# A change to a kernel

A Trainium2 kernel in Tile. Each change is traced through the code before it is run; then its result is given, and at the end why.

## The inputs

From the reference program:

~~~python
D_MODEL = 1024
BATCH = 1
SEQ = 512
DEPTH = 1
HEAD_DIM = 64
DIFF_HEADS = 8
DIFF_VDIM = 2 * HEAD_DIM
NSA_HEADS = 16
NSA_GROUPS = 4
NSA_HPG = NSA_HEADS // NSA_GROUPS
CMP_BLOCK = 32
CMP_STRIDE = 16
CMP_HIDDEN = 256
SEL_BLOCK = 64
SEL_TOP = 16
WINDOW = 512
FORCED_SCORE = 1e4
D_FF = 4 * D_MODEL
ROPE_THETA = 10000.0
EPS = 1e-6
Q_BLOCK = 128
DIFF_QK = DIFF_HEADS * 2 * HEAD_DIM
DIFF_V = DIFF_HEADS * DIFF_VDIM
NSA_Q = NSA_HEADS * HEAD_DIM
NSA_KV = NSA_GROUPS * HEAD_DIM
NSA_GATE = NSA_HEADS * 3
MERGE_GATE = 2 * D_MODEL
COLUMN_SPLITS = (DIFF_QK, DIFF_QK, DIFF_V, NSA_Q, NSA_KV, NSA_KV, NSA_KV, NSA_KV, NSA_KV, NSA_KV, NSA_GATE, MERGE_GATE)
D_IN = DIFF_QK * 2 + DIFF_V + NSA_Q + 6 * NSA_KV + NSA_GATE + MERGE_GATE
DEPTH_2 = 2
N_HEADS_A = D_MODEL // HEAD_DIM
WIDTH_A = N_HEADS_A * HEAD_DIM
N_Q_HEADS_B = D_MODEL // HEAD_DIM
N_KV_HEADS_B = 4
GROUP_B = N_Q_HEADS_B // N_KV_HEADS_B
WIDTH_B = N_Q_HEADS_B * HEAD_DIM
WINDOW_2 = 128
def setup_inputs(seed=0):
    out = dict(first_inputs(seed))
    for name, value in second_inputs(seed + 1).items():
        if name != "x":
            out[name + "_2"] = value
    return out
def setup_inputs(seed=0):
    import zlib
    import numpy as np
    out = dict(_drawn_inputs(seed))
    spreads = {}
    factors = {'ln_mix_g': 3.172,
     'diff_q_norm_g': 5.131,
     'diff_k_norm_g': 6.444,
     'diff_lambda_q1': 8.0,
     'diff_lambda_k2': 3.293,
     'diff_subln_g': 5.649,
     'nsa_q_norm_g': 8.0,
     'nsa_k_norm_g': 8.0,
     'cmp_pos_k': 8.0,
     'cmp_pos_v': 3.539,
     'ln_mlp_g': 3.121,
     'norm_a_g_2': 8.0,
     'b_forget_2': 8.0,
     'qnorm_a_g_2': 8.0,
     'knorm_a_g_2': 8.0,
     'kv_norm_g_2': 8.0,
     'knorm_b_g_2': 8.0,
     'norm_b_g_2': 8.0,
     'qnorm_b_g_2': 8.0,
     'sinks_2': 55.136}
    for name, (base, spread) in spreads.items():
        noise = np.random.default_rng([zlib.crc32(name.encode()), seed]).standard_normal(out[name].shape)
        drawn = base * np.exp(spread * noise) if base else spread * noise
        out[name] = __import__('jax').numpy.asarray(drawn.astype(out[name].dtype))
    for name, factor in factors.items():
        out[name] = (out[name] * factor).astype(out[name].dtype)
    return out
~~~

## The kernel

This version passes the check below. Parts that the changes do not touch are left out, as marked.

~~~python
import math
from contextlib import ExitStack
import numpy as np
import concourse.bass as bass
import concourse.tile as tile
from concourse import mybir
from concourse._compat import with_exitstack
F32 = mybir.dt.float32
F32R = mybir.dt.float32r
I32 = mybir.dt.int32
AF = mybir.ActivationFunctionType
ALU = mybir.AluOpType
AX = mybir.AxisListType
P = 128
S = 512
D = 1024
NT = 4
EPS = 1e-6
BIG = 1e30
def _const_layout():
    off, cur = {}, 0
    for name, n in (("ident", 128), ("mc", 512), ("mcmp", 128), ("cos", 128), ("sin", 128),
                    ("cosc", 32), ("sinc", 32), ("ms", 256), ("invf", 8), ("u", 512)):
        off[name] = (cur, n)
        cur += n
    return off, cur
# ... lines 27 to 29 left out
    def put(name, a):
        o, w = off[name]
        c[:, o:o + w] = np.asarray(a, np.float32).reshape(P, w)
    p = np.arange(P)
    k = np.arange(P)
    tri = np.where(k[None, :] > p[:, None], np.float32(BIG), np.float32(0))
    put("ident", np.eye(P))
    put("mc", np.concatenate([np.zeros((P, 384)), tri], 1))
    put("ms", np.concatenate([np.where(k[None, :] > p[:, None], 0, np.float32(BIG)), tri], 1))
    half = 32
    inv = np.power(np.float32(10000.0), -np.arange(half, dtype=np.float32) / np.float32(half)).astype(np.float32)
    pos = (np.arange(NT)[None, :] * P + p[:, None]).astype(np.float32)
    ang = (pos[:, :, None] * inv).astype(np.float32).astype(np.float64)
    put("cos", np.cos(ang))
    put("sin", np.sin(ang))
    cen = ((p % 32) * 16 + 15.5).astype(np.float32)
    ang = (cen[:, None] * inv).astype(np.float32).astype(np.float64)
    put("cosc", np.cos(ang))
    put("sinc", np.sin(ang))
    n_ = np.arange(32)
    ok = (n_ * 16 + 31 <= pos[:, :, None]) & (n_ < 31)
    put("mcmp", np.where(ok, 0, np.float32(BIG)))
    inv2 = np.power(np.float32(500000.0), -np.arange(0, 16, 2, dtype=np.float32) / np.float32(16)).astype(np.float32)
    put("invf", np.broadcast_to(inv2, (P, 8)))
    put("u", np.concatenate([(p[:, None] <= k[None, :]).astype(np.float32), np.ones((P, 384))], 1))
    return c
def two_pi_parts(n=7, bits=8):
    from fractions import Fraction
    pi = Fraction(314159265358979323846264338327950288419716939937510582097494, 10 ** 59)
    rest, out = 2 * pi, []
    for _ in range(n):
        e = math.floor(math.log2(float(rest)))
        q = Fraction(2) ** (e - bits + 1)
        v = (rest // q) * q
        out.append(float(v))
        rest -= v
    return out
TCKW = dict(schedule_with_timeline_sim=True)
class Pipe:
    def __init__(self):
        self.units = []
    def push(self, *stages):
        self.units.append(stages)
        n = len(self.units) - 1
        for k in range(max(0, n - 5), n + 1):
            if n - k < len(self.units[k]) and self.units[k][n - k] is not None:
                self.units[k][n - k]()
class Net:
    def __init__(self, ctx, tc, a, cst, out):
        self.tc, self.nc, self.a, self.out = tc, tc.nc, a, out
        nc = self.nc
        psum = bass.MemoryType.PSUM
        self.cp = ctx.enter_context(tc.tile_pool(name="cp", bufs=1))
        self.sp = ctx.enter_context(tc.tile_pool(name="sp", bufs=1))
        self.pp = ctx.enter_context(tc.tile_pool(name="pp", bufs=1, space=psum))
        self.dp = ctx.enter_context(tc.tile_pool(name="dp", bufs=1, space=bass.MemoryType.DRAM))
        self.n = 0
        self.wn = self.en = 0
        self.cst_dram = cst
        self.c_off, _ = _const_layout()
        w = self.c_off["cos"][0]
        ct = self.cp.tile([P, w], F32, name="consts")
        nc.scalar.dma_start(ct, cst[:, :w])
        self.c = {k: ct[:, o:o + n] for k, (o, n) in self.c_off.items() if o < w}
        self.ident = self.c["ident"]
        self.mhalf = self.cp.tile([P, 16], F32, name="mhalf")
        nc.gpsimd.memset(self.mhalf, -0.5)
    BUFS = dict(fa=4, yb=4, v8=2, q4=3, wh=4, wr=2, xk=4, pc=1, T3=2, T2=3, T1=3, T0=3, E1=2, p0=1, p1=2, st=4, sg=3,
                nw=4, oy=3, tab=4, sm=6, sa=12, sb=8, sd=16)
    POOL = (1, 2)
    PBUFS = dict(dn=3, s=2, tp=2, pv=1)
    def t(self, tag, shape, dt=F32):
        self.n += 1
        return self.sp.tile(shape, dt, tag=tag, name=f"{tag}_{self.n}", bufs=self.BUFS[tag])
    def ps(self, tag, shape):
        self.n += 1
        return self.pp.tile(shape, F32, tag=tag, name=f"ps{tag}_{self.n}", bufs=self.PBUFS[tag])
    def const(self, tag, first, last):
        o, (p, n) = self.c_off[first][0], self.c_off[last]
        v = self.t(tag, [P, p + n - o])
        self.nc.scalar.dma_start(v, self.cst_dram[:, o:p + n])
        return {k: v[:, a - o:a - o + m] for k, (a, m) in self.c_off.items() if o <= a <= p}
    def dram(self, name, shape):
        return self.dp.tile(shape, F32, name=name)
    def sm(self, n, dt=F32, tag="sd"):
        return self.t("sm" if n > 16 else tag, [P, n], dt)
    def vec(self, name, ap):
        n = ap.shape[-1]
        v = self.sm(n)
        self.nc.sync.dma_start(v, ap.partition_broadcast(P))
        return v
    def split(self, hi, lo, x, eng=None):
        self.nc.scalar.copy(hi, x)
        (eng or self.nc.vector).tensor_sub(lo, x, hi.bitcast(F32))
    def split_scaled(self, hi, lo, x, s):
        self.nc.scalar.mul(hi, x, s)
        self.nc.vector.scalar_tensor_tensor(lo, x, s, hi.bitcast(F32), op0=ALU.mult, op1=ALU.subtract)
    def weights(self, w, nk, cols, gain=None, k0=0):
        nc = self.nc
        n = sum(c[1] for c in cols)
        per = 4 if n <= 256 else 3
        res = []
        for k in range(0, nk, per):
            m = min(per, nk - k)
            raw = self.t("wr", [P, m, n])
            o = 0
            for c0, cn in cols:
                nc.sync.dma_start(
                    raw[:, :, o:o + cn],
                    w[(k0 + k) * P:(k0 + k + m) * P, c0:c0 + cn].rearrange("(c p) n -> p c n", p=P))
                o += cn
            step = 2 if n <= 256 else 1
            for i0 in range(0, m, step):
                i1 = min(i0 + step, m)
                u = self.t("wh", [P, 2, i1 - i0, n], F32R)
                hi, lo, r = u[:, 0], u[:, 1], raw[:, i0:i1]
                if gain is not None:
                    for i in range(i1 - i0):
                        g = gain[:, k0 + k + i0 + i:k0 + k + i0 + i + 1]
                        nc.gpsimd.tensor_scalar(r[:, i], r[:, i], g, 1.0, op0=ALU.mult, op1=ALU.mult)
                self.wn += 1
                self.split(hi, lo, r, nc.gpsimd if self.wn % self.POOL[1] < self.POOL[0] else None)
                res.append([(hi[:, i], lo[:, i]) for i in range(i1 - i0)])
        return res
    def mm3(self, ps, left, right, start, stop):
        nc = self.nc
        (lh, ll), (rh, rl) = left, right
        nc.tensor.matmul(ps, lh, rh, start=start, stop=False)
        nc.tensor.matmul(ps, lh, rl, start=False, stop=False)
        nc.tensor.matmul(ps, ll, rh, start=False, stop=stop)
    def dense_tok(self, x, w, n, evac, single=False):
        nk = sum(len(u) for u in w)
        cut = lambda v, t: tuple(a[:, t * P:(t + 1) * P] for a in v)
        if single:
            for t in range(NT):
                ps = self.ps("dn", [P, 1, n])
                k = 0
                for u in w:
                    for wk in u:
                        self.mm3(ps[:, 0], cut(x[k], t), wk, k == 0, k == nk - 1)
                        k += 1
                evac(ps, t, 1)
            return
        per = 2 if n <= 256 else 1
        pss = [self.ps("dn" if i < 3 else "s", [P, per, n]) for i in range(NT // per)]
        k0 = 0
        for u in w:
            last = k0 + len(u) == nk
            for t in range(NT):
                for i, wk in enumerate(u):
                    self.mm3(pss[t // per][:, t % per], cut(x[k0 + i], t), wk, k0 + i == 0 and t % per == 0,
                             last and i == len(u) - 1 and t % per == per - 1)
                if last and t % per == per - 1:
                    evac(pss[t // per], t - per + 1, per)
            k0 += len(u)
    def dense_feat(self, x, w, m, evac, halves=False):
        nk = sum(len(u) for u in w)
        cut = lambda v, j: tuple(a[:, j * P:(j + 1) * P] for a in v)
        pss = [self.ps("dn", [P, S]) for _ in range(m)]
        if halves:
            for h in range(2):
                for j in range(m):
                    k = 0
                    for u in w:
                        for wk in u:
                            self.mm3(pss[j][:, h * 256:(h + 1) * 256], cut(wk, j),
                                     tuple(v[:, h * 256:(h + 1) * 256] for v in x[k]), k == 0, k == nk - 1)
                            k += 1
                    if h == 1:
                        evac(j, pss[j])
            return
        k0 = 0
        for u in w:
            last = k0 + len(u) == nk
            for j in range(m):
                for i, wk in enumerate(u):
                    self.mm3(pss[j], cut(wk, j), x[k0 + i], k0 + i == 0, last and i == len(u) - 1)
                if last:
                    evac(j, pss[j])
            k0 += len(u)
    def rstd(self, ss, n, w, eps=None, tag="sd"):
        nc = self.nc
        v = self.sm(w, tag=tag)
        if eps is None:
            nc.gpsimd.tensor_scalar(v, ss, 1.0 / n, EPS, op0=ALU.mult, op1=ALU.add)
        else:
            nc.vector.scalar_tensor_tensor(v, ss, 1.0 / n, eps, op0=ALU.mult, op1=ALU.add)
        r = self.sm(w, tag=tag)
        nc.gpsimd.tensor_tensor(r, v, self.mhalf[:, :w], op=ALU.pow)
        return r
    def feat_tiles(self, tag):
        tl = [[self.t(tag, [P, 4, S], F32R) for _ in range(2)] for _ in range(2)]
        return tl, [(tl[0][k // 4][:, k % 4, :], tl[1][k // 4][:, k % 4, :]) for k in range(8)]
    def sumsq(self, x, acc):
        j = self.t("nw", [P, 512])
        n = x.shape[-1]
        self.nc.scalar.activation(j[:, :n], x, AF.Square, accum_out=acc)
    def norm_tile(self, tl, t, x, ss, g, tag="nw"):
        nc = self.nc
        r = self.rstd(ss, D, 1)
        for h in range(2):
            y = self.t(tag, [P, 512])
            xs = x[:, h * 512:(h + 1) * 512]
            if g is None:
                nc.vector.tensor_scalar(y, xs, r, None, op0=ALU.mult)
            else:
                nc.vector.scalar_tensor_tensor(y, xs, r, g[:, h * 512:(h + 1) * 512], op0=ALU.mult, op1=ALU.mult)
            ps = self.ps("tp", [P, 4, P])
            for c in range(4):
                nc.tensor.transpose(ps[:, c], y[:, c * P:(c + 1) * P], self.ident)
            self.split(tl[0][h][:, :, t * P:(t + 1) * P], tl[1][h][:, :, t * P:(t + 1) * P], ps)
    def gain_row(self, ap):
        g = self.t("p0", [P, D])
        self.nc.sync.dma_start(g, ap.partition_broadcast(P))
        return g
    def rope_tab(self, gvec, scale, cos, sin, nt):
        nc = self.nc
        tab = self.t("tab" if nt > 1 else "st", [P, 2, nt, 64])
        g = self.sm(64)
        nc.gpsimd.tensor_scalar(g, gvec, scale, None, op0=ALU.mult)
        gn = self.sm(64)
        nc.gpsimd.tensor_scalar(gn, gvec, -scale, None, op0=ALU.mult)
        cos = cos.rearrange("p (t d) -> p t d", d=32)
        sin = sin.rearrange("p (t d) -> p t d", d=32)
        b = lambda v: v.unsqueeze(1).to_broadcast([P, nt, 32])
        nc.gpsimd.tensor_tensor(tab[:, 0, :, 0:32], cos, b(g[:, 0:32]), op=ALU.mult)
        nc.gpsimd.tensor_tensor(tab[:, 0, :, 32:64], cos, b(g[:, 32:64]), op=ALU.mult)
        nc.gpsimd.tensor_tensor(tab[:, 1, :, 0:32], sin, b(gn[:, 32:64]), op=ALU.mult)
        nc.gpsimd.tensor_tensor(tab[:, 1, :, 32:64], sin, b(g[:, 0:32]), op=ALU.mult)
        return tab
    def head_norm(self, ps, nh):
        nc = self.nc
        v = ps.rearrange("p (h d) -> p h d", d=64)
        sq = self.t("nw", [P, nh, 64])
        nc.scalar.activation(sq.rearrange("p h d -> p (h d)"), ps, AF.Square)
        ss = self.sm(nh)
        nc.vector.tensor_reduce(ss, sq, axis=AX.X, op=ALU.add)
        return v, self.rstd(ss, 64, nh), sq
# ... lines 268 to 284 left out
    def q_stacks(self, src, gain=None, tag="st"):
        nc = self.nc
        ps = self.ps("tp", [P, S])
# ... lines 288 to 290 left out
        for h in range(2):
            st = self.t(tag, [P, S], F32R)
            a, b = slice(64 * h, 64 * h + 64), slice(64 - 64 * h, 128 - 64 * h)
            if gain is None:
                nc.scalar.copy(st[a], ps[a])
                nc.vector.tensor_sub(st[b], ps[a], st[a].bitcast(F32))
            else:
                nc.scalar.mul(st[a], ps[a], gain[a])
                nc.vector.scalar_tensor_tensor(st[b], ps[a], gain[a], st[a].bitcast(F32),
# ... lines 300 to 304 left out
        ps = self.ps("tp", [P, S])
# ... lines 306 to 315 left out
    def etile(self, t):
        return self.t(f"T{t}", [P, P * (t + 1)])
    def etiles(self, alt=False):
        self.en += 1
        tag = "E1" if alt and self.en % 2 else "T3"
        return [self.etile(t) for t in range(3)] + [self.t(tag, [P, S])]
    def score_tile(self, t, q, k, e, st, extra=None):
# ... lines 323 to 325 left out
        ps = self.ps("s", [P, S])
        qt = q[:, t * P:(t + 1) * P]
        nc.tensor.matmul(ps[:, :n], qt, kh[:, :n], start=True, stop=False)
        nc.tensor.matmul(ps[:, :n], qt, kl[:, :n], start=False, stop=(extra is None))
        if extra is not None:
            fq, fk = extra
            nc.tensor.matmul(ps[:, :n], fq[:, t * P:(t + 1) * P], fk[:, :n], start=False, stop=True)
        nc.vector.tensor_tensor_reduce(e, ps[:, :n], self.c["mc"][:, S - n:], 1.0, 3e38,
                                       ALU.add, ALU.min, st[:, t:t + 1])
        nc.scalar.activation(e, e, AF.Exp, bias=st[:, t:t + 1], scale=-1.0, accum_out=st[:, 4 + t:5 + t])
    def scores(self, q, k, e, st, extra=None):
        for t in range(NT - 1, -1, -1):
            self.score_tile(t, q, k, e[t], st, extra)
    def scale_rows(self, e, r):
        for t in range(NT):
            self.nc.gpsimd.tensor_scalar(e[t], e[t], r[:, t:t + 1], 1.0, op0=ALU.mult, op1=ALU.mult)
    def p_transposed(self, e):
        nc = self.nc
        res = []
        for js in ((0,), (1,), (2, 3)):
# ... lines 346 to 349 left out
            for j in js:
                at.append((o, (4 - j) * P))
                for t in range(j, NT):
                    nc.tensor.transpose(ps[:, o:o + P], e[t][:, j * P:(j + 1) * P], self.ident)
                    o += P
            pt = self.t("p0" if js == (0,) else "p1", [P, 2, n], F32R)
            self.split(pt[:, 0], pt[:, 1], ps[:, :n])
            res += [(pt[:, 0, a:a + w], pt[:, 1, a:a + w]) for a, w in at]
        return res
    def pv(self, ov, pt, vs, start, stop):
        nc = self.nc
        for j in range(NT):
            for i in range(2):
                nc.tensor.matmul(ov[:, j * P:], vs(j), pt[j][i], start=(start and j == 0 and i == 0),
                                 stop=(stop and j == NT - 1 and i == 1))
    def o_merge(self, y, ov, h):
        nc = self.nc
        a, b = slice(64 * h, 64 * h + 64), slice(64 - 64 * h, 128 - 64 * h)
        nc.scalar.copy(y[a], ov[b])
        nc.vector.tensor_add(y[a], y[a], ov[a])
    def recip_rows(self, st, gate=None, extra=None):
        nc = self.nc
        r = self.sm(4, tag="sa")
        nc.vector.reciprocal(r, st[:, 4:8])
        if gate is not None:
            nc.vector.tensor_tensor(r, r, gate, op=ALU.mult)
        return r
    def load_x(self, gain):
        x = self.a["x"]
        xs = []
        for i in range(2):
            xt = self.t("v8", [P, 2, D])
            for j in range(2):
                self.nc.sync.dma_start(xt[:, j], x[0, (2 * i + j) * P:(2 * i + j + 1) * P, :])
                xs.append(xt[:, j])
                if i + j == 0:
                    g = self.gain_row(gain)
        return xs, g
    def norm_all(self, xs, g):
        tl, x = self.feat_tiles("fa")
        ss = []
        for t in range(NT):
            ss.append(self.sm(1))
            self.nc.scalar.activation(self.t("xk", [P, D]), xs[t], AF.Square, accum_out=ss[t])
        for t in range(NT):
            self.norm_tile(tl, t, xs[t], ss[t], g, tag="st")
        return x
    def sigm2(self, ps):
        th = self.t("nw", [P, S])
        self.nc.scalar.activation(th, ps, AF.Tanh, scale=0.5)
        return th
    def diff_setup(self):
# ... lines 402 to 413 left out
        nl = self.cp.tile([P, 1], F32, name="neglam")
# ... lines 415 to 417 left out
        sg = self.cp.tile([P, 1], F32, name="subln")
# ... lines 419 to 421 left out
    def diff_inproj(self, p):
# ... lines 423 to 425 left out
        def part(i, c0):
            qk[i] = self.t("q4", [P, NT, 256])
            wt = self.weights(w, 8, [(c0 + 256 * p, 256)])
            self.dense_tok(self.h, wt, 256, lambda ps, t0, nt: self.qk_rope(
                ps, self.dtab[i], t0, nt, qk[i][:, t0:t0 + nt]))
        def part_v():
# ... lines 432 to 434 left out
            if p == 0:
                self.ng = ng = self.cp.tile([P, NT, 48], F32, name="ng")
                cols.append((5632, 48))
            wt = self.weights(w, 8, cols)
            def ev(ps, t0, nt):
                if p == 0:
                    v = ng[:, t0:t0 + nt]
                    nc.scalar.activation(v, ps[:, :, 256:304], AF.Tanh, scale=0.5)
                    nc.gpsimd.tensor_scalar(v, v, 0.5, 0.5, op0=ALU.mult, op1=ALU.add)
                self.split(vs[:, t0:t0 + nt, :, 0, :], vs[:, t0:t0 + nt, :, 1, :],
                           ps[:, :, 0:256].rearrange("p t (h e) -> p t h e", e=128))
            self.dense_tok(self.h, wt, sum(c[1] for c in cols), ev)
        return qk, r, (lambda: part(1, 1024), lambda: part(0, 0), part_v)
    def diff_unit(self, qk, vs, hh, dst):
        nc = self.nc
        w = {}
        def stacks():
            w["q"] = self.q_stacks(lambda t: qk[0][:, t, hh * 128:(hh + 1) * 128])
            w["k"] = self.k_stacks(lambda t: qk[1][:, t, hh * 128:(hh + 1) * 128])
# ... lines 454 to 466 left out
        def values():
            pt = self.p_transposed(w["e"])
            o = self.t("oy", [P, NT, 128])
            for tp in range(2):
                po = self.ps("pv", [P, 2, 2, 128])
                for i in range(2):
                    t = tp * 2 + i
                    dst_ps = po[:, i].rearrange("p c e -> p (c e)")
                    for j in range(t + 1):
                        rhs = vs["v"][:, j, hh].rearrange("p c e -> p (c e)")
                        for part in range(2):
                            nc.tensor.matmul(dst_ps, pt[j][part][:, (t - j) * P:(t - j + 1) * P], rhs,
                                             start=(j == 0 and part == 0), stop=(j == t and part == 1))
                osl = o[:, tp * 2:tp * 2 + 2]
                nc.scalar.copy(osl, po[:, :, 0])
# ... lines 482 to 492 left out
        def finish():
            ps = self.ps("tp", [P, S])
            for t in range(NT):
                nc.tensor.transpose(ps[:, t * P:(t + 1) * P], w["o"][:, t], self.ident)
            hi, lo = dst()
            self.split_scaled(hi, lo, ps, self.subln)
        return stacks, softmax, values, finish
    def y_store(self, tag, small=()):
        tiles = {}
        def get(k):
            if k in small:
                if k not in tiles:
                    tiles[k] = self.t("xk", [P, 1, 2, S], F32R)
                v = tiles[k][:, 0]
            else:
                if k // 2 * 2 not in tiles:
                    tiles[k // 2 * 2] = self.t(tag, [P, 2, 2, S], F32R)
                v = tiles[k // 2 * 2][:, k % 2]
            return v[:, 0], v[:, 1]
        return get
    def nsa_cmp_in(self, i):
        nc = self.nc
        if i == 0:
            self.kcvc = self.dram("kcvc", [S, 512])
        kc = self.kcvc
        wt = self.weights(self.a["w_in"][0], 8, [(4096 + 256 * i, 256)])
        def ev(ps, t0, nt):
            s = self.t("nw", [P, nt, 256])
            nc.scalar.copy(s, ps)
            nc.sync.dma_start(
                kc[t0 * P:(t0 + nt) * P, 256 * i:256 * i + 256].rearrange("(t p) n -> p t n", p=P), s)
        self.dense_tok(self.h, wt, 256, ev)
    def nsa_setup(self):
        self.nk = [self.t("q4", [P, NT, 2, 2, 64]) for _ in range(2)]
        self.nvs = []
    def nsa_k(self, i):
        wt = self.weights(self.a["w_in"][0], 8, [((4608, 5120)[i], 256)])
        self.dense_tok(self.h, wt, 256, lambda ps, t0, nt: self.qk_rope(
            ps, self.ntab[1 + i], t0, nt, [v[:, t0:t0 + nt, :, i] for v in self.nk]))
    def nsa_v(self, i):
        self.nvs.append(self.v_inproj(self.a["w_in"][0], (4864, 5376)[i]))
    def v_inproj(self, w, c0, gain=None, x=None):
        vs = self.t("v8", [P, NT, 4, 2, 64], F32R)
        wt = self.weights(w, 8, [(c0, 256)], gain=gain)
        self.dense_tok(x or self.h, wt, 256, lambda ps, t0, nt: self.split(
            vs[:, t0:t0 + nt, :, 0, :], vs[:, t0:t0 + nt, :, 1, :],
            ps.rearrange("p t (h e) -> p t h e", e=64)))
        return vs
    def compress(self, i, pos, w1, w2):
        nc = self.nc
        kbs = []
        for half in range(2):
            kb = self.t("xk", [P, 16, 64])
            nc.gpsimd.memset(kb, 0.0)
            for g in range(4):
                src = self.kcvc[16 * half:, 256 * i + g * 64:256 * i + g * 64 + 64]
                nc.sync.dma_start(kb[g * 32:g * 32 + 31],
                                  bass.AP(src.tensor, src.offset, [[16 * 512, 31], [512, 16], [1, 64]]))
            kbs.append(kb.rearrange("p l d -> p (l d)"))
        pn = self.t("sg", [P, 128])
        nc.sync.dma_start(pn[:16], pos.rearrange("(a b) d -> a (b d)", b=2))
        pp = self.ps("tp", [P, S])
        nc.tensor.transpose(pp[:, :16], pn[:16], self.ident[:16, :16])
        pT = self.sm(16)
        nc.scalar.copy(pT, pp[:, :16])
        ps = self.ps("pv", [P, 256])
        for b in range(4):
            wt = self.weights(w1, 4, [(0, 256)], k0=4 * b)
            tp = self.ps("tp", [P, 4, P])
            for c in range(4):
                k = (b * 4 + c) % 8
                nc.tensor.transpose(tp[:, c], kbs[b // 2][:, k * P:(k + 1) * P], self.ident)
            y = self.t("sg", [P, 4, P])
            nc.vector.tensor_tensor(y, tp, pT[:, b * 4:b * 4 + 4].unsqueeze(2).to_broadcast([P, 4, P]), op=ALU.add)
            bt = self.t(("p0", "pc")[b % 2], [P, 2, 4, P], F32R)
            self.split(bt[:, 0], bt[:, 1], y)
            for c in range(4):
                self.mm3(ps, (bt[:, 0, c], bt[:, 1, c]), wt[c // 2][c % 2], b == 0 and c == 0, b == 3 and c == 3)
            if b % 2 == 0:
                yield
        u = self.t("sg", [P, 256])
        nc.scalar.activation(u, ps, AF.Square)
        nc.vector.tensor_scalar(u, u, 0.044715, 1.0, op0=ALU.mult, op1=ALU.add)
        nc.vector.tensor_tensor(u, u, ps, op=ALU.mult)
        nc.scalar.activation(u, u, AF.Tanh, scale=math.sqrt(2.0 / math.pi))
        nc.vector.scalar_tensor_tensor(u, u, 1.0, ps, op0=ALU.add, op1=ALU.mult)
        nc.vector.tensor_scalar(u, u, 0.5, None, op0=ALU.mult)
        yield u, w2
    def compress_hidden(self, uw):
        nc = self.nc
        u, w2 = uw
        tp = self.ps("tp", [P, 2, P])
        for c in range(2):
            nc.tensor.transpose(tp[:, c], u[:, c * P:(c + 1) * P], self.ident)
        w2r = self.t("sg", [P, 2, 64])
        nc.sync.dma_start(w2r, w2.rearrange("(c p) d -> p c d", p=P))
        w2s = self.t("sg", [P, 2, 2, 64], F32R)
        self.split(w2s[:, 0], w2s[:, 1], w2r)
        return tp, w2s
    def compress_k(self, uw):
        nc = self.nc
        tp, w2s = self.compress_hidden(uw)
        hs = self.t("sg", [P, 2, 2, P], F32R)
        self.split(hs[:, 0], hs[:, 1], tp)
        ps = self.ps("s", [P, 64])
        for k in range(2):
            self.mm3(ps, (hs[:, 0, k], hs[:, 1, k]), (w2s[:, 0, k], w2s[:, 1, k]), k == 0, k == 1)
        y = self.t("sg", [P, 4, 64])
        nc.scalar.copy(y[:, 0], ps)
        ss = self.sm(1)
        nc.scalar.activation(y[:, 1], y[:, 0], AF.Square, accum_out=ss)
        r = self.rstd(ss, 64, 1)
        nc.vector.tensor_scalar(y[:, 0], y[:, 0], r, None, op0=ALU.mult)
        tab = self.ntabc
        nc.vector.tensor_tensor(y[:, 2, 0:32], y[:, 0, 32:64], tab[:, 1, 0, 0:32], op=ALU.mult)
        nc.vector.tensor_tensor(y[:, 2, 32:64], y[:, 0, 0:32], tab[:, 1, 0, 32:64], op=ALU.mult)
        nc.vector.tensor_tensor(y[:, 0], y[:, 0], tab[:, 0, 0], op=ALU.mult)
        nc.vector.tensor_tensor(y[:, 0], y[:, 0], y[:, 2], op=ALU.add)
        return y[:, 0]
    def compress_k_stack(self, y):
        nc = self.nc
        kps = self.ps("tp", [P, P])
        nc.tensor.transpose(kps[:64], y, self.ident)
        kc = self.cp.tile([P, 2, P], F32R, name="kcmp")
        self.split(kc[:64, 0], kc[:64, 1], kps[:64])
        nc.sync.dma_start(kc[64:].bitcast(F32), kc[:64].bitcast(F32))
        self.kcmp = kc
    def compress_v(self, uw):
        tp, w2s = self.compress_hidden(uw)
        vc = self.t("tab", [P, 4, 2, 64], F32R)
        ps = self.ps("s", [P, 4, 64])
        hv = tp.rearrange("p c (g n) -> p c g n", n=32)
        hr = [self.t("xk", [P, 2, 4, 4, 32], F32R) for _ in range(2)]
        for c in range(2):
            src = hv[:, c].unsqueeze(2).to_broadcast([P, 4, 4, 32])
            self.split(hr[0][:, c], hr[1][:, c], src)
        for g in range(4):
            for k in range(2):
                self.mm3(ps[:, g], tuple(v[:, k, g].rearrange("p a b -> p (a b)") for v in hr),
                         (w2s[:, 0, k], w2s[:, 1, k]), k == 0, k == 1)
        self.split(vc[:, :, 0], vc[:, :, 1], ps)
        self.vcmp = vc
    def nsa_q(self, g):
        nq = self.t("q4", [P, NT, 256])
        wt = self.weights(self.a["w_in"][0], 8, [(3072 + 256 * g, 256)])
        self.dense_tok(self.h, wt, 256, lambda ps, t0, nt: self.qk_rope(
            ps, self.ntab[0], t0, nt, nq[:, t0:t0 + nt]))
        return nq
    def nsa_group(self, g, nq, ystore):
# ... lines 642 to 644 left out
        def queries(p):
            w["q"][2 * p:2 * p + 2] = self.q_stacks(lambda t: nq[g][:, t, p * 128:(p + 1) * 128], tag=("st", "sg")[p])
        def keys():
            w["k"] = self.k_stacks(lambda t: self.nk[g // 2][:, t, g % 2].rearrange("p b d -> p (b d)"))
            queries(0)
# ... lines 650 to 675 left out
        def cmp_probs():
            tp = self.ps("tp", [P, S])
            for t in range(NT):
                nc.tensor.transpose(tp[:, t * P:(t + 1) * P], w["t"][:, t].rearrange("p h n -> p (h n)"), self.ident)
            pc = self.t("pc", [P, 2, S], F32R)
            self.split(pc[:, 0], pc[:, 1], tp)
            w["p"] = pc
        def unit(hh, b):
            def softmax():
                e, st = self.etiles(True), self.sm(8, tag="sa")
                self.scores(w["q"][hh], w["k"][b], e, st)
                self.scale_rows(e, self.recip_rows(st, gate=gv[:, :, 4 * g + hh, 1 + b]))
                w[hh, b] = e
            def values():
# ... lines 690 to 695 left out
                ov = w["o"]
                self.pv(ov, pt, lambda j: self.nvs[b][:, j, g].rearrange("p c d -> p (c d)"), b == 0, False)
                if b == 0:
                    return
                rows = slice(32 * hh, 32 * hh + 32)
                vcg = self.vcmp[rows, g].rearrange("p c d -> p (c d)")
                for i in range(2):
                    nc.tensor.matmul(ov, vcg, w["p"][rows, i], start=False, stop=(i == 1))
                self.o_merge(w["y"], ov, h)
                if h == 1:
# ... lines 706 to 709 left out
    def block1_mix(self):
# ... lines 711 to 721 left out
        def diff(p, hh):
            qk, vs, _ = pairs[p]
            pipe.push(*self.diff_unit(qk, vs, hh, lambda: yd(2 * p + hh)))
# ... lines 725 to 733 left out
        pd = self.dram("pdiff", [8, P, S])
        ths = [self.dram("gate0", [8, P, S]), self.dram("gate1", [8, P, S])]
        def proj_diff(c):
            ydl = [yd(k) for k in range(8)]
            wp = self.weights(a["w_proj_diff"][0], 8, [(256 * c, 256)])
            def ev_p(j, ps):
                s = self.t("nw", [P, S])
                nc.scalar.copy(s, ps)
                nc.sync.dma_start(pd[2 * c + j], s)
            self.dense_feat(ydl, wp, 2, ev_p)
        def gate(i, c):
            wg = self.weights(a["w_in"][0], 8, [(5680 + 1024 * i + 256 * c, 256)])
            self.dense_feat(self.h, wg, 2, lambda j, ps: nc.sync.dma_start(ths[i][2 * c + j], self.sigm2(ps)))
        diff(3, 0)
        self.nsa_cmp_in(0)
        diff(3, 1)
        self.nsa_setup()
        cst = self.const("tab", "cos", "sinc")
        cos, sin = cst["cos"], cst["sin"]
        gk = lambda i: self.vec(f"nkg{i}", a["nsa_k_norm_g"][0, i])
        self.ntab = [self.rope_tab(self.vec("nqg", a["nsa_q_norm_g"][0]), -0.125, cos, sin, NT),
                     self.rope_tab(gk(1), 1.0, cos, sin, NT),
                     self.rope_tab(gk(2), 1.0, cos, sin, NT)]
        self.ntabc = self.rope_tab(gk(0), 1.0, cst["cosc"], cst["sinc"], 1)
        self.nsa_cmp_in(1)
        pipe.push()
        self.nsa_k(0)
        pipe.push()
        self.nsa_v(0)
        pipe.push()
        nq = self.nsa_q(0)
        ck = self.compress(0, a["cmp_pos_k"][0], a["cmp_k_w1"][0], a["cmp_k_w2"][0])
        cv = self.compress(1, a["cmp_pos_v"][0], a["cmp_v_w1"][0], a["cmp_v_w2"][0])
        next(ck)
        self.nsa_k(1)
        next(ck)
        self.nsa_v(1)
        uk = next(ck)
        next(cv)
        gate(0, 0)
        y = self.compress_k(uk)
        next(cv)
        uv = next(cv)
        self.compress_k_stack(y)
        gate(1, 0)
        self.compress_v(uv)
        yn = self.y_store("yb")
        nqs = [nq]
        groups = [self.nsa_group(g, nqs, yn) for g in range(4)]
        for f in groups[0][:3]:
            f()
        nqs.append(self.nsa_q(1))
        groups[0][3]()
        last = None
        fill = {}
        for c, n in enumerate((0, 1, 2, 4)):
            fill[n] = [lambda c=c: proj_diff(c)]
        fill[6] = [lambda: nqs.append(self.nsa_q(2))]
        fill[14] = [lambda: nqs.append(self.nsa_q(3))]
        for k, n in enumerate((9, 12, 17, 20, 24, 28)):
            fill[n] = [lambda k=k: gate(k % 2, 1 + k // 2)]
        for n in range(32):
            g, i = n // 8, n % 8
            softmax, values = groups[g][4][i]
            softmax()
            if last is not None:
                last()
            last = values
            if g < 3 and i in (4, 5, 7):
                groups[g + 1][(4, 5, 7).index(i)]()
            if g > 0 and i == 0:
                groups[g][3]()
            for f in fill.get(n, ()):
                f()
        last()
        tl, mt = self.feat_tiles("fa")
        ynl = [yn(k) for k in range(8)]
        for c in range(4):
            wp = self.weights(a["w_proj_nsa"][0], 8, [(256 * c, 256)])
            def ev(j, ps):
                k = 2 * c + j
                th = [self.t("nw", [P, S]) for _ in range(2)]
                for i in range(2):
                    nc.sync.dma_start(th[i], ths[i][k])
                pr = self.t("nw", [P, S])
                nc.sync.dma_start(pr, pd[k])
                nc.vector.scalar_tensor_tensor(pr, th[0], 1.0, pr, op0=ALU.add, op1=ALU.mult)
                nc.vector.scalar_tensor_tensor(th[1], th[1], 1.0, ps, op0=ALU.add, op1=ALU.mult)
                th = th[1]
                nc.vector.tensor_tensor(th, th, pr, op=ALU.add)
                self.split_scaled(mt[k][0], mt[k][1], th, 0.5)
            self.dense_feat(ynl, wp, 2, ev)
        return mt
    def out_res(self, mt, w, res_src, evac_last, tags=("v8", "v8"), cut=8):
        nc = self.nc
        r = {}
        def part(k0, k1):
            if k0 == 0:
                r["x"] = x = []
                for tag in tags:
                    for _ in range(1 if tag == "v8" else 2):
                        xt = self.t(tag, [P, 2 if tag == "v8" else 1, D])
                        for j in range(xt.shape[1]):
                            nc.sync.dma_start(xt[:, j], res_src(len(x)))
                            x.append((xt, j))
                r["ss"] = self.sm(16)
            ss = r["ss"]
            xl = [mt(k) for k in range(k0, k1)]
            for c in range(4):
                wt = self.weights(w, k1 - k0, [(256 * c, 256)], k0=k0)
                def ev(ps, t0, nt):
                    cols = slice(256 * c, 256 * c + 256)
                    xt, j = r["x"][t0]
                    if xt.shape[1] == nt or nt == 1:
                        nc.vector.tensor_add(xt[:, j:j + nt, cols], xt[:, j:j + nt, cols], ps)
                    else:
                        for i in range(nt):
                            v = r["x"][t0 + i][0][:, 0, cols]
                            nc.vector.tensor_add(v, v, ps[:, i])
                    if k1 < 8:
                        return
                    for i in range(nt):
                        t = t0 + i
                        xt, j = r["x"][t]
                        if evac_last is None:
                            nc.sync.dma_start(self.out[0, t * P:(t + 1) * P, cols], xt[:, j, cols])
                            continue
                        self.sumsq(xt[:, j, cols], ss[:, t * 4 + c:t * 4 + c + 1])
                        if c == 3:
                            s1 = self.sm(1)
                            nc.vector.tensor_reduce(s1, ss[:, t * 4:t * 4 + 4], axis=AX.X, op=ALU.add)
                            evac_last(t, xt[:, j], s1)
                self.dense_tok(xl, wt, 256, ev, single=(c == 3 and k1 == 8))
            return r["x"]
        if cut == 8:
            return part(0, 8)
        return lambda: part(0, cut), lambda: part(cut, 8)
    def mlp(self, h, xt, evac_last):
        nc, a = self.nc, self.a
        ss = self.sm(16)
        for qt in range(4):
            act = self.y_store("fa", range(4, 8) if qt % 2 == 0 else range(4))
            for c in range(4):
                wt = self.weights(a["w_mlp_up"][0], 8, [(1024 * qt + 256 * c, 256)])
                def ev(j, ps):
                    hi, lo = act(2 * c + j)
                    r = self.t("nw", [P, S])
                    nc.scalar.activation(r, ps, AF.Relu)
                    nc.vector.tensor_tensor(r, r, ps, op=ALU.mult)
                    self.wn += 1
                    self.split(hi, lo, r, self.nc.gpsimd if self.wn % self.POOL[1] < self.POOL[0] else None)
                self.dense_feat(h, wt, 2, ev, halves=(qt == 0 and c == 0))
            al = [act(k) for k in range(8)]
            for c in range(4):
                wt = self.weights(a["w_mlp_down"][0], 8, [(256 * c, 256)], k0=8 * qt)
                def ev(ps, t0, nt):
                    xv, j = xt[t0]
# ... lines 891 to 894 left out
                    for i in range(nt):
                        t = t0 + i
                        self.sumsq(x[:, i], ss[:, t * 4 + c:t * 4 + c + 1])
                        if c == 3:
                            s1 = self.sm(1)
                            nc.vector.tensor_reduce(s1, ss[:, t * 4:t * 4 + 4], axis=AX.X, op=ALU.add)
                            evac_last(t, xt[t][0][:, xt[t][1]], s1)
                self.dense_tok(al, wt, 256, ev, single=(qt == 3 and c == 3))
    def fox_inproj(self, gi, fl):
        nc, a = self.nc, self.a
        w = a["w_in_a_2"][0]
        qk, r = [None, None], {}
        def part(i, c0):
            qk[i] = self.t("q4", [P, NT, 256])
            cols = [(c0 + 256 * gi, 256)]
            f = gi == 0 and i == 1
            if f:
                cols.append((3072, 16))
            def ev(ps, t0, nt):
                if f:
                    nc.vector.tensor_tensor(fl[:, t0], ps[:, 0, 256:272], self.bf, op=ALU.add)
                if nt == 1:
                    src = ps[:, 0, 0:256]
                else:
                    src = ps.rearrange("p t n -> p (t n)")
                v, r, sq = self.head_norm(src, nt * 4)
                nc.vector.tensor_tensor(qk[i][:, t0:t0 + nt].rearrange("p t (h d) -> p (t h) d", d=64), v,
                                        r.unsqueeze(2).to_broadcast([P, nt * 4, 64]), op=ALU.mult)
            wt = self.weights(w, 8, cols)
            self.dense_tok(self.h, wt, sum(c[1] for c in cols), ev)
        def part_v():
            r["v"] = self.v_inproj(w, 2048 + 256 * gi)
        return qk, r, (lambda: part(1, 1024), lambda: part(0, 0), part_v)
    def fox_decay(self, fl):
# ... lines 929 to 931 left out
        W = 64
# ... lines 933 to 947 left out
        ps = self.ps("tp", [P, S])
# ... lines 949 to 969 left out
    def fox_units(self, gi, qk, vs, sg, ystore):
        nc = self.nc
        w = {}
        def unit(hh):
            p, h = hh // 2, hh % 2
            def stacks():
                if hh == 0:
                    fq = self.t("tab", [P, S], F32R)
                    fk = self.t("tab", [P, S], F32R)
                    for b in range(4):
                        nc.sync.dma_start(fq[32 * b:32 * b + 6].bitcast(F32), self.foxq[4 * gi + b])
                        nc.sync.dma_start(fk[32 * b:32 * b + 6].bitcast(F32), self.foxk[4 * gi + b])
                    w["f"] = fq, fk
                w["q", p] = self.q_stacks(lambda t: qk[0][:, t, p * 128:(p + 1) * 128], gain=self.gqk)
                w["k", p] = self.k_stacks(lambda t: qk[1][:, t, p * 128:(p + 1) * 128])
            def softmax():
                e, st = self.etiles(True), self.sm(8, tag="sa")
                fq, fk = w["f"]
                rows = slice(32 * hh, 32 * hh + 6)
                self.scores(w["q", p][h], w["k", p][h], e, st, extra=(fq[rows], fk[rows]))
                self.scale_rows(e, self.recip_rows(st))
                w["e", hh] = e
            def values():
                if h == 0:
                    w["y"] = self.t("oy", [P, S])
                y = w["y"]
                pt = self.p_transposed(w["e", hh])
                ov = self.ps("pv", [P, S])
                self.pv(ov, pt, lambda j: vs["v"][:, j, hh].rearrange("p c d -> p (c d)"), True, True)
                self.o_merge(y, ov, h)
                if h == 1:
                    nc.vector.tensor_tensor(y, y, sg[p], op=ALU.mult)
                    hi, lo = ystore(2 * gi + p)
                    self.split_scaled(hi, lo, y, 0.5)
            return (stacks if h == 0 else None), softmax, values
        return [unit(hh) for hh in range(4)]
    def gate_chunks(self, x, w, c0, res, gain=None):
        nc = self.nc
        wt = self.weights(w, 8, [(c0, 256)], gain=gain)
        def ev(j, ps):
            g = self.t("sg", [P, S])
            nc.scalar.activation(g, ps, AF.Tanh, scale=0.5)
            nc.vector.scalar_tensor_tensor(g, g, 1.0, ps, op0=ALU.add, op1=ALU.mult)
            res.append(g)
        self.dense_feat(x, wt, 2, ev)
    def fox(self, res_src, evac_last):
        nc, a = self.nc, self.a
        self.bf = self.vec("bforget", a["b_forget_2"][0])
        gq = self.cp.tile([P, 2], F32, name="foxg")
# ... lines 1019 to 1021 left out
        gqk = self.cp.tile([P, 1], F32, name="foxgqk")
        nc.vector.scalar_tensor_tensor(gqk, gq[:, 0:1], -0.125, gq[:, 1:2], op0=ALU.mult, op1=ALU.mult)
        self.gqk = gqk
        fl = self.cp.tile([P, NT, 16], F32, name="fl")
# ... lines 1026 to 1039 left out
        for g in range(4):
            gate(g)
            k, q, v = ins[g + 1][2] if g < 3 else (None, None, None)
            pipe.push(*units[4 * g])
            if k:
# ... lines 1045 to 1057 left out
    def rope2_setup(self):
# ... lines 1059 to 1063 left out
        W = 32
# ... lines 1065 to 1113 left out
    def swa_setup(self):
        nc, a = self.nc, self.a
        self.c.update(self.const("tab", "ms", "invf"))
        self.rope2_setup()
        self.sink = self.vec("sinks", a["sinks_2"][0])
        self.nsink = self.cp.tile([P, 16], F32, name="nsink")
        nc.vector.tensor_scalar(self.nsink, self.sink, -1.0, None, op0=ALU.mult)
        gk = self.cp.tile([P, 8], F32, name="gkv")
        nc.sync.dma_start(gk, a["kv_norm_g_2"].rearrange("(c p) -> p c", p=P))
        gb = self.cp.tile([P, 8], F32, name="gb")
        nc.sync.dma_start(gb, a["norm_b_g_2"][0].rearrange("(c p) -> p c", p=P))
        self.gkv, self.gb = gk, gb
    def swa_units(self, gi, q, kv, sg, ystore):
# ... lines 1127 to 1129 left out
        def unit(hh):
            p, h = hh // 2, hh % 2
            hd = 4 * gi + hh
            def stacks():
                if hh == 0 and gi % 2 == 0:
                    self.swk = self.k_stacks(lambda t: kk[:, t, gi * 64:gi * 64 + 128])
                if hh == 0:
                    w["k"] = self.swk[gi % 2]
                w["q", p] = self.q_stacks(lambda t: q[0][:, t, p * 128:(p + 1) * 128])
            def softmax():
# ... lines 1140 to 1143 left out
                for t in range(NT):
# ... lines 1145 to 1147 left out
                    qt = w["q", p][h][:, t * P:(t + 1) * P]
                    nc.tensor.matmul(ps[:, :n], qt, kh[:, k0:k0 + n], start=True, stop=False)
                    nc.tensor.matmul(ps[:, :n], qt, kl[:, k0:k0 + n], start=False, stop=True)
                    nc.vector.tensor_tensor_reduce(e[t], ps[:, :n], self.c["ms"][:, 256 - n:], 1.0,
                                                   self.nsink[:, hd:hd + 1], ALU.add, ALU.min, st[:, t:t + 1])
# ... lines 1153 to 1161 left out
            def values():
# ... lines 1163 to 1167 left out
                for js in ((0, 1), (2, 3)):
                    n = sum(2 if j < 3 else 1 for j in js) * P
                    ps = self.ps("tp", [P, S])
                    o = 0
                    at = []
                    for j in js:
                        m = 0
                        for t in (j, j + 1):
                            if t < NT:
                                src = e[t][:, 0:128] if t == j + 1 or t == 0 else e[t][:, 128:256]
                                nc.tensor.transpose(ps[:, o + m:o + m + P], src, self.ident)
                                m += P
                        at.append((o, m))
                        o += m
                    pt = self.t("p0" if n == 512 else "p1", [P, 2, n], F32R)
                    self.split(pt[:, 0], pt[:, 1], ps[:, :n])
                    pts += [(pt[:, 0, o_:o_ + w_], pt[:, 1, o_:o_ + w_]) for o_, w_ in at]
                ov = self.ps("pv", [P, S])
                for j in (0, 2, 1, 3):
                    for i in range(2):
                        n = pts[j][i].shape[-1]
                        nc.tensor.matmul(ov[:, j * P:j * P + n], vs[:, j, gi].rearrange("p c d -> p (c d)"),
                                         pts[j][i], start=(j == 0 and i == 0), stop=(j == 3 and i == 1))
                self.o_merge(y, ov, h)
                if h == 1:
                    nc.vector.tensor_tensor(y, y, sg[p], op=ALU.mult)
                    hi, lo = ystore(2 * gi + p)
                    self.split_scaled(hi, lo, y, 0.5)
            return (stacks if h == 0 else None), softmax, values
        return [unit(hh) for hh in range(4)]
    def swa(self, res_src):
        a = self.a
        w = a["w_in_b_2"][0]
        kk = self.t("q4", [P, NT, 256])
        wt = self.weights(a["w_kv_2"], 8, [(0, 256)], gain=self.gkv)
        self.dense_tok(self.h, wt, 256, lambda ps, t0, nt: self.qk_rope2(
            ps, self.tab2[1], t0, nt, kk[:, t0:t0 + nt]), single=True)
        vs = self.v_inproj(a["w_kv_2"], 256, gain=self.gkv)
        ys = self.y_store("fa")
        out = self.out_res(ys, a["w_out_b_2"][0], res_src, None, tags=("v8", "q4"), cut=6)
        qs = [[] for _ in range(4)]
        def inq(gi):
            q = self.t("q4", [P, NT, 256])
            qs[gi].append(q)
            wt = self.weights(w, 8, [(256 * gi, 256)], gain=self.gb)
            self.dense_tok(self.h, wt, 256, lambda ps, t0, nt: self.qk_rope2(
                ps, self.tab2[0], t0, nt, q[:, t0:t0 + nt]))
        sgs = [[] for _ in range(4)]
# ... lines 1216 to 1240 left out
        def norm_next(key, t, x, ss, g):
            nc.sync.dma_start(xd[key][t * P:(t + 1) * P, :], x)
            if key not in f:
                f[key] = self.feat_tiles("yb")
            self.norm_tile(f[key][0], t, x, ss, g)
# ... lines 1246 to 1251 left out
def tile_net(ctx, tc, args, cst, out):
    Net(ctx, tc, args, cst, out).run()
def kernel(**inputs):
    import concourse.bacc as bacc
    from concourse.bass_utils import run_bass_kernel_spmd
    nc = bacc.Bacc("TRN2", target_bir_lowering=False, num_devices=1)
    arrays, args = {}, {}
    for name, v in inputs.items():
        v = np.ascontiguousarray(v)
        arrays[f"in_{name}_dram"] = v
        args[name] = nc.dram_tensor(f"in_{name}_dram", v.shape, mybir.dt.from_np(v.dtype), kind="ExternalInput").ap()
    c = make_consts()
    arrays["in_consts_dram"] = c
    cst = nc.dram_tensor("in_consts_dram", c.shape, F32, kind="ExternalInput").ap()
    out = nc.dram_tensor("out_0_dram", (1, S, D), F32, kind="ExternalOutput").ap()
# ... lines 1267 to 1271 left out
~~~

## The check

Each version is built for the chip and then run in the instruction-level simulator with its race detector on. The run must end, and the outputs must be finite and agree with the reference within bounds. A version can fail by a data race, a semaphore race, a deadlock, NaN or inf, wrong values, a read of memory that it has not written, or a refusal by the build. The simulator fills memory that was never written with NaN and refuses most reads of bytes that still belong to an earlier tile. Tile gives a tile its slot at its first write; tiles of one tag take their slots in the order in which the code first writes them, while other ready work may be reordered; a deadlock over slots is found when the kernel is built.

## Change 1, to the kernel above

~~~diff
--- before.py
+++ after.py
@@ -97,6 +97,8 @@
     BUFS = dict(fa=4, yb=4, v8=2, q4=3, wh=4, wr=2, xk=4, pc=1, T3=2, T2=3, T1=3, T0=3, E1=2, p0=1, p1=2, st=4, sg=3,
                 nw=4, oy=3, tab=4, sm=6, sa=12, sb=8, sd=16)
     POOL = (1, 2)
+    STEP = 1
+    SINGLE = False
     PBUFS = dict(dn=3, s=2, tp=2, pv=1)
     def t(self, tag, shape, dt=F32):
         self.n += 1
@@ -138,7 +140,7 @@
                     raw[:, :, o:o + cn],
                     w[(k0 + k) * P:(k0 + k + m) * P, c0:c0 + cn].rearrange("(c p) n -> p c n", p=P))
                 o += cn
-            step = 2 if n <= 256 else 1
+            step = self.STEP if n <= 256 else 1
             for i0 in range(0, m, step):
                 i1 = min(i0 + step, m)
                 u = self.t("wh", [P, 2, i1 - i0, n], F32R)
@@ -160,7 +162,7 @@
     def dense_tok(self, x, w, n, evac, single=False):
         nk = sum(len(u) for u in w)
         cut = lambda v, t: tuple(a[:, t * P:(t + 1) * P] for a in v)
-        if single:
+        if single and self.SINGLE:
             for t in range(NT):
                 ps = self.ps("dn", [P, 1, n])
                 k = 0
@@ -186,7 +188,7 @@
         nk = sum(len(u) for u in w)
         cut = lambda v, j: tuple(a[:, j * P:(j + 1) * P] for a in v)
         pss = [self.ps("dn", [P, S]) for _ in range(m)]
-        if halves:
+        if halves and self.SINGLE:
             for h in range(2):
                 for j in range(m):
                     k = 0
@@ -567,7 +569,7 @@
             bt = self.t(("p0", "pc")[b % 2], [P, 2, 4, P], F32R)
             self.split(bt[:, 0], bt[:, 1], y)
             for c in range(4):
-                self.mm3(ps, (bt[:, 0, c], bt[:, 1, c]), wt[c // 2][c % 2], b == 0 and c == 0, b == 3 and c == 3)
+                self.mm3(ps, (bt[:, 0, c], bt[:, 1, c]), [v for u in wt for v in u][c], b == 0 and c == 0, b == 3 and c == 3)
             if b % 2 == 0:
                 yield
         u = self.t("sg", [P, 256])
@@ -801,7 +803,7 @@
             last = values
             if g < 3 and i in (4, 5, 7):
                 groups[g + 1][(4, 5, 7).index(i)]()
-            if g > 0 and i == 0:
+            if g > 0 and i == 1:
                 groups[g][3]()
             for f in fill.get(n, ()):
                 f()
~~~

### Trace

1. Hunks in order.
   - New class values `STEP = 1`, `SINGLE = False`.
   - `weights`: `step` for n <= 256 goes from 2 to 1. This touches the shape and count of tag `wh` (4 slots).
   - `dense_tok`: the `single` branch is now off. This touches the `dn` banks and the `nt` seen by `evac`.
   - `dense_feat`: the `halves` branch is off.
   - `compress`: `wt` is indexed through a flat list.
   - `block1_mix`: `groups[g][3]()` moves from i == 0 to i == 1. This touches tags `tp` and `pc` and `w["p"]`.

2. `weights`, nk = 8, n = 256: per = 4, so k = 0 and k = 4 each have m = 4. `range(0, 4, 1)` gives i0 = 0, 1, 2, 3, and each tile is [P, 2, 1, 256], 2048 bytes per partition instead of 4096. The gain index `k0 + k + i0 + i` has i = 0 only, so it covers 0..7 once. `res` holds eight lists of one pair. For n = 304 the step was already 1, at 2432 bytes. The `wh` slot shrinks, so space does not grow.

3. Eight `wh` tiles now pass through four slots. Does any consumer need more than four together? In the general branch of `dense_tok`, `for u in w` is outermost: u0 is used for t = 0..3 and never again. Its slot frees for tile 4, and likewise tile 3's slot for tile 7. `dense_feat` has the same order. Tile 4's split may wait on matmuls written later in the code, but those need only tile 0, `x` and `dn`, none of which depends on tile 4.

4. The two branches that would break this are `if single` (t outermost, all eight tiles live until t = 3) and `if halves` (likewise). With four slots, tile 4 would wait on tile 0, which is needed again for t = 3 (in `halves`, for h = 1), and that pass cannot go ahead of tiles 4..7: t = 3 needs one of the three `dn` slots that t = 0..2 hold, and h = 1 writes the same `pss[j]` bank behind h = 0. Both are guarded by `and self.SINGLE`, which is False, so neither is reached.

5. Does the general branch accumulate correctly with `len(u)` = 1? per = 2, `pss` is two `dn` tiles of [P, 2, 256], one 2 KiB bank each. At k0 = 0, t = 0 starts and t = 1 does not. The Trainium skill's PSUM page says a starting matmul clears the written bits over the bank, so t = 1's other columns find clear bits and overwrite. At k0 = 4 all four t add. At k0 = 7, `last` is true; t = 1 and t = 3 stop and evacuate. This holds for the final k.

6. Do callers that passed `single` accept `nt` = 2? In `out_res`, tags ("v8","v8") give `xt.shape[1] == nt`. For ("v8","q4") at t0 = 2 the shape is 1, so the `else` loop adds `ps[:, i]` per tile. The c == 3 norm work loops `for i in range(nt)`. In `swa`, `qk_rope2` writes `kk[:, t0:t0 + nt]`, the same call form that `inq` uses with pairs. The `mlp` lines 891 to 894 are left out; c = 0..2 of qt = 3 already pass pairs to that `ev`, and the printed rest loops over nt.

7. `halves` off at qt = 0, c = 0: `pss[j]` is [P, 512], one full bank, with k0 = 0 starting and k0 = 7 stopping. `evac(j, pss[j])` comes after the last matmul for that j. The same sum is formed over all 512 tokens.

8. `self.wn` now advances eight times per call. `self.wn % 2 < 1` still alternates GpSimd and Vector. The GpSimd operands are `lo`, `r`, `hi`, all SBUF, so the ban on PSUM for GpSimd is respected.

9. `compress`: `weights(w1, 4, ...)` gives four one-pair lists; the flat list has index c = 0..3. The old `wt[c // 2][c % 2]` would index out of range at c = 1, and it is replaced. Four tiles fill the four slots exactly; their matmuls wait on `bt`, which needs `tp` and `kbs`, not another `wh`. The four are used before either yield.

10. The move: at g = 1, n = 8 runs softmax(8), values(7); n = 9 runs softmax(9), values(8), then `cmp_probs`; n = 10 runs values(9). Is `w["p"]` read too early? values(8) must be b = 0: `pv(..., b == 0, False)` starts the bank that b = 1 finishes, so each head's b = 0 precedes its b = 1 (the list itself is left out). `if b == 0: return` precedes the read. The first read is values(9), after the write. g = 3 gives 25 and 26.

11. Is the one `pc` slot overwritten early? Its last reader is values(7) of the old group, written at n = 8, and its release orders the new write. `w["t"]` lives one trip longer; its tag is left out. `cmp_probs` needs only `tp`, `pc`, `w["t"]`, and the added wait on values(8)'s `tp` tiles ends with splits into `p0`/`p1`, so no printed line closes a cycle. `pv` is untouched while o is open.

12. Forecast: no fault follows from the printed lines. The riskiest new access is tile 4's reuse of tile 0's `wh` slot, closed by `for u in w` outermost with `SINGLE = False`; the late `w["p"]` is closed by `if b == 0: return`. A pass is expected.

Verdict before the run: it passes the check (chance of passing: 88 in 100).

### Result

The version passed the check.

## Why change 1 passed

A near version deadlocked:

~~~text
DeadlockException: Deadlock detected!
Tile wh_1872_9707 (needed by I-9708, InstTensorCopy from kernel.py::124) is waiting for a slot of tag 'wh' of pool 'sp' (bufs=4); all of that tag's slots are held by wh_1867_9693, wh_1868_9696, wh_1869_9699, wh_1870_9702.
Tile wr_1886_9842 (needed by I-9843, InstDMACopy from kernel.py::139) is waiting for a slot of tag 'wr' of pool 'sp' (bufs=2); all of that tag's slots are held by wr_1871_9705, wr_1881_9828.
Tile p0_2387_13539 (needed by I-13540, InstDMACopy from kernel.py::112) is waiting for a slot of tag 'p0' of pool 'sp' (bufs=1); all of that tag's slots are held by p0_1864_9686.
[cut]
~~~

From that version to this one:

~~~diff
--- before.py
+++ after.py
@@ -189,5 +189,5 @@
         cut = lambda v, j: tuple(a[:, j * P:(j + 1) * P] for a in v)
         pss = [self.ps("dn", [P, S]) for _ in range(m)]
-        if halves:
+        if halves and self.SINGLE:
             for h in range(2):
                 for j in range(m):
~~~

The easiest break was the `wh` ring. With `STEP = 1`, a 256-column call with nk = 8 makes eight tiles for four slots.

`if halves and self.SINGLE:` keeps the first `mlp` call in the general branch. There `for u in w` is outermost, so each tile is finished with before the next tile's matmuls.

The near version kept plain `if halves:`. Its h = 0, j = 0 pass needs all eight tiles, yet every tile is needed again for j = 1 and for h = 1. The h = 1 pass writes the same `pss[j]` bank behind h = 0, which puts tile 4's first matmul before tile 0's reuse for h = 1, so tile 4 waits for a slot that cannot free.

The message says this: `wh_1872` waits while `wh_1867` to `wh_1870` hold the slots. The names fit `mlp` at qt = 0, c = 0: `wr_1871` lies between tiles 3 and 4, and counting on from it through four more `wh`, two `dn`, one `fa` and two `nw` tiles gives the next call's `wr_1881` and then `wr_1886`. The `wr` wait likely follows from the same block; the link to `p0_1864` is in cut lines.

Before the change, `step = 2` made four tiles, which fit. The rule, that a slot frees only after its tile's last use, comes from the message and the stated Tile slot behaviour.

The trace in hindsight. The forecast was right. Steps 3 and 4 decided it: outer `for u in w`, and both branches off; step 4 described the near version's deadlock.

Step 8 is false in "advances eight times per call": `weights(w1, 4, ...)` advances it four times, and the `cut=6` calls six and two.

Step 6 rested on the left-out `mlp` lines and `qk_rope2`; steps 10 and 11 rested on the left-out unit list and the contents of `groups[g][3]`. The pass settles for the simulator that pairs suit the former `single` callers, and for the build that the later `groups[g][3]()` closes no slot cycle. A chip was not run.

To carry over. When a change makes more, smaller tiles under one tag, check every loop that consumes them: one that revisits all tiles after an inner pass, where the revisit cannot be reordered ahead of that pass, needs a slot for each, while one that finishes each tile first does not.
